# A change to a kernel

A Trainium2 kernel in raw Bass. Each change is traced through the code before it is run; then its result is given, and at the end why.

## The inputs

From the reference program:

~~~python
D_MODEL = 1024
BATCH = 1
SEQ = 256
DEPTH = 1
GRID_W = 64
CTX_LEN = 256
A_HEADS = 8
A_HEAD_DIM = 64
D_A = A_HEADS * A_HEAD_DIM
LORA_W = 64
LORA_A = 64
LORA_G = 128
B_HEADS = 8
B_HEAD_DIM = 64
D_B = B_HEADS * B_HEAD_DIM
WIN_H = 8
WIN_W = 16
N_EXPERTS = 16
N_GROUPS = 4
EXPERTS_PER_GROUP = N_EXPERTS // N_GROUPS
TOP_K = 2
D_EXPERT = 512
RMS_EPS = 1e-6
GN_EPS = 64e-5
IN_SPLITS = (D_A, D_A, D_A, 2 * LORA_W, 2 * LORA_A, LORA_G, D_B, D_B, D_B, D_MODEL, D_MODEL)
IN_COLS = sum(IN_SPLITS)
IN_OFFSETS = tuple(int(o) for o in np.cumsum(IN_SPLITS)[:-1])
DEPTH_2 = 2
HEAD_DIM = 64
POOL_WIDTH = D_MODEL // 4
POOL_WINDOWS = (2, 4, 8, 16)
N_POOL_GROUPS = len(POOL_WINDOWS)
POOL_GC = POOL_WIDTH // N_POOL_GROUPS
ATTN_WIDTH = D_MODEL - POOL_WIDTH
N_ATTN_HEADS = ATTN_WIDTH // HEAD_DIM
DIL_PATTERNS = ((128, 1), (512, 4), (2048, 16))
HEADS_PER_PATTERN = N_ATTN_HEADS // len(DIL_PATTERNS)
ROT_DIM = HEAD_DIM // 4
ROPE_THETA = 500000.0
BLK = 128
PLE_DIM = 256
def setup_inputs(seed=0):
    out = dict(first_inputs(seed))
    for name, value in second_inputs(seed + 1).items():
        if name != "x":
            out[name + "_2"] = value
    return out
def setup_inputs(seed=0):
    import zlib
    import numpy as np
    out = dict(_drawn_inputs(seed))
    spreads = {}
    factors = {'rw_w_lora_b': 5.422,
     'rw_k_k': 2.828,
     'rw_k_a': 3.783,
     'rw_ln_g': 3.91,
     'rw_ln_b': 7.392,
     'na_q_g': 8.0,
     'na_k_g': 8.0,
     'na_rpb': 3.584,
     'norm1_2': 5.631,
     'pool_scale_2': 5.9,
     'norm2_2': 8.029,
     'norm3_2': 200.0,
     'final_norm_2': 21.448,
     'p_2': 4.937,
     'w_gate_2': 7.021,
     'w_ple_2': 4.935}
    for name, (base, spread) in spreads.items():
        noise = np.random.default_rng([zlib.crc32(name.encode()), seed]).standard_normal(out[name].shape)
        drawn = base * np.exp(spread * noise) if base else spread * noise
        out[name] = jnp.asarray(drawn.astype(out[name].dtype))
    for name, factor in factors.items():
        out[name] = (out[name] * factor).astype(out[name].dtype)
    return out
~~~

## The kernel

This version passes the check below. Parts that the changes do not touch are left out, as marked.

~~~python
from contextlib import ExitStack
import itertools
import concourse.bass as bass
from concourse import mybir
F32 = mybir.dt.float32
F32R = mybir.dt.float32r
I32 = mybir.dt.int32
ALU = mybir.AluOpType
ACT = mybir.ActivationFunctionType
AX = mybir.AxisListType.X
P = 128
KB = 1024
def two_block_kernel(nc, a, out):
    T, D = a["x"].shape[1], a["x"].shape[2]
    KT = D // P
    NT = T // P
# ... lines 17 to 20 left out
    E = a["router_w"].shape[1]
# ... lines 22 to 1635 left out
    slotk = rtr.take("slotk", [P, NT, E])
# ... lines 1637 to 1650 left out
    slot1 = lr.take("slot1", [P, P])
# ... lines 1652 to 1654 left out
    pickd = [lr.take(f"pickd{i}", [P, NT, P], F32R) for i in range(2)]
# ... lines 1656 to 1667 left out
    X = {"fdone": s_macc, "fwh": s_mps, "fwl": s_mev, "gat": s_mread, "gaA": s_mrows, "gaV": s_mcolp, "hT": s_mask,
         "acc": s_yb, "tH": s_sig, "tL": s_rz, "G": s_unit, "mask": s_x, "cnt": s_bias[0], "idx": s_modw[3],
         "slots": s_gst[0], "rows": s_gst[1], "zrow": s_rt, "coll": s_qg, "u": sem("last_product_half"),
         "zero": sem("zero_row_made")}
    XB = {"fdone": N_MOD - 4, "fwh": N_MOD - 4, "fwl": N_MOD - 4, "gat": 4, "gaA": 4, "gaV": 5, "hT": 4, "acc": NT,
          "tH": 1, "tL": 1, "G": NW, "mask": 32, "cnt": 16 * 2 * H, "idx": 16, "slots": 64, "rows": 64, "zrow": 16,
          "coll": 64, "u": 0, "zero": 0}
    x_raw, x_raw0 = s_modw[0:NSLOT], (16 * (1 + (N_MOD - 4) // 2), 16 * (1 + (N_MOD - 4) // 2), 16)
    x_out, x_out0 = (s_rtd, s_bias[1]), (16, 16 * 2 * H)
    def since(name, n):
        return XB[name] + n
# ... lines 1679 to 1688 left out
    def merge_pool(pool):
# ... lines 1690 to 1703 left out
        pool.iota(slot1[:, :], pattern=[[1, P]], base=1, channel_multiplier=0, allow_small_or_imprecise_dtypes=True)
# ... lines 1705 to 1856 left out
            dve.wait_ge(s_ssq, 2 + t)
            dve.tensor_scalar(n2st[:, 2 + t:3 + t], n2st[:, t:t + 1], 1.0 / D, EPS, ALU.mult, ALU.add
                              ).then_inc(s_var, 1)
            dve.wait_ge(s_sqrt, 2 + t)
            dve.reciprocal(n2st[:, 6 + t:7 + t], n2st[:, 4 + t:5 + t])
            dve.drain()
            dve.scalar_tensor_tensor(out=htok[:, t, :], in0=xres[:, t, :], scalar=n2st[:, 6 + t:7 + t],
                                     in1=sc2[:, :], op0=ALU.mult, op1=ALU.mult)
            dve.drain()
        else:
            dve.tensor_tensor(htok[:, t, :], htok[:, t, :], sh2[:, :], ALU.add).then_inc(s_h, 1)
    def h2low_vector(dve, j):
        dve.wait_ge(s_hH, NU_T + j + 1)
        dve.tensor_tensor(hdst(act2L, j), bank3(j), hdst(act2H, j).bitcast(F32), ALU.subtract).then_inc(s_hL, 1)
    def route_vector(dve):
        x1_vector(dve, 1, 0)
        norm2_vector(dve, 0, 1)
        x1_vector(dve, 1, 1)
        norm2_vector(dve, 0, 2)
        norm2_vector(dve, 1, 1)
        norm2_vector(dve, 1, 2)
        for j in range(4):
            h2low_vector(dve, j)
        split_low(dve, n_w3(0))
        dve.wait_ge(M["scoT"], 1)
        dve.wait_ge(M["rank"], 1)
        dve.tensor_copy(sco[:, :, :], psum[:, 6, 0:NT * E].rearrange("p (t e) -> p t e", t=NT))
        dve.drain()
        step = lambda i: dve.drain()
        step(dve.tensor_tensor(sel[:, :, :], sco[:, :, :], rbias[:, :].unsqueeze(1).to_broadcast([P, NT, E]),
                               ALU.add))
        s4 = sel[:, :, :].rearrange("p t (g e) -> p (t g) e", e=GE)
        dve.tensor_tensor(pair[:, :, 0:3], s4[:, :, 0:3], s4[:, :, 1:4], ALU.add)
        dve.tensor_tensor(pair[:, :, 3:5], s4[:, :, 0:2], s4[:, :, 2:4], ALU.add)
        step(dve.tensor_tensor(pair[:, :, 5:6], s4[:, :, 0:1], s4[:, :, 3:4], ALU.add))
        step(dve.tensor_reduce(gs4[:, :, :].rearrange("p t g -> p (t g)"), pair[:, :, :], AX, ALU.max))
        def first_max(mask, vals, ranks, n):
            tmp = tmpr[:, :, 0:n]
            step(dve.tensor_reduce(mx1[:, :], vals, AX, ALU.max))
            step(dve.tensor_tensor(tmp, vals, bc(mx1[:, :], n), ALU.is_equal))
            step(dve.tensor_tensor(tmp, tmp, ranks, ALU.mult))
            step(dve.tensor_reduce(mx1[:, :], tmp, AX, ALU.max))
            step(dve.tensor_tensor(mask, ranks, bc(mx1[:, :], n), ALU.is_equal))
        first_max(gmask[:, :, :], gs4[:, :, :], rank4[:, :, :], NG)
        g16 = gmask[:, :, :].rearrange("p t g -> p (t g)")
        s16 = s4
        step(dve.tensor_tensor(s16, s16, bc(g16, GE), ALU.mult))
        step(dve.tensor_scalar(g16, g16, -NEG, NEG, ALU.mult, ALU.add))
        step(dve.tensor_tensor(s16, s16, bc(g16, GE), ALU.add))
        first_max(oh[:, 0, :, :], sel[:, :, :], rank16[:, :, :], E)
        step(dve.scalar_tensor_tensor(out=sel[:, :, :].rearrange("p t e -> p (t e)"),
                                      in0=oh[:, 0, :, :].rearrange("p t e -> p (t e)"), scalar=4 * NEG,
                                      in1=sel[:, :, :].rearrange("p t e -> p (t e)"),
                                      op0=ALU.mult, op1=ALU.add))
        first_max(oh[:, 1, :, :], sel[:, :, :], rank16[:, :, :], E)
        dve.tensor_tensor(picked[:, :, :], oh[:, 0, :, :], oh[:, 1, :, :], ALU.add)
        dve.drain().then_inc(X["mask"], 1)
        step(dve.tensor_tensor(gate[:, :, :], picked[:, :, :], sco[:, :, :], ALU.mult))
        step(dve.tensor_reduce(mx1[:, :], gate[:, :, :], AX, ALU.add))
        step(dve.reciprocal(mx1[:, :], mx1[:, :]))
        step(dve.tensor_tensor(gate[:, :, :], gate[:, :, :], bc(mx1[:, :], E), ALU.mult))
        order_vector(dve)
    def by_place(x):
        return x.unsqueeze(1).to_broadcast([P, E, E])
    def order_vector(dve):
        def step(ins):
            dve.drain()
        dve.wait_ge(X["cnt"], since("cnt", 1))
        step(dve.scalar_tensor_tensor(out=keys[:, :], in0=psum[:, 5, 0:E], scalar=float(E), in1=rev[:, :],
                                      op0=ALU.mult, op1=ALU.add))
        step(dve.tensor_tensor(perm[:, :, :], by_place(keys[:, :]), bc(keys[:, :], E), ALU.is_gt))
        step(dve.tensor_reduce(rank[:, :], perm[:, :, :], AX, ALU.add))
        step(dve.tensor_tensor(perm[:, :, :], by_place(rank[:, :]), bc(eid[:, :], E), ALU.is_equal))
        step(dve.tensor_tensor(tmpe[:, :, :], perm[:, :, :], by_place(eid[:, :]), ALU.mult))
        step(dve.tensor_reduce(keys[:, :], tmpe[:, :, :], AX, ALU.add))
        dve.tensor_copy(idxi[:, :], keys[:, :])
        dve.drain().then_inc(X["idx"], 1)
        step(dve.tensor_copy(posn[:, :, :], psum[:, 5, E:3 * E].rearrange("p (t e) -> p t e", t=NT)))
        step(dve.scalar_tensor_tensor(out=posv[:, :, :], in0=posn[:, :, :], scalar=1.0, in1=picked[:, :, :],
                                      op0=ALU.add, op1=ALU.mult))
# ... lines 1937 to 1942 stand in the diff
            dve.drain()
        for t in range(NT):
            step(dve.tensor_tensor(tmpe[:, :, :], perm[:, :, :], by_place(gate[:, t, :]), ALU.mult))
            step(dve.tensor_reduce(gater[:, t, :], tmpe[:, :, :], AX, ALU.add))
        none = float(row_of(NLIST + 1))
        step(dve.tensor_scalar(keys[:, :], rank[:, :], 2.5, None, ALU.is_gt))
        step(dve.scalar_tensor_tensor(out=keys[:, :], in0=rank[:, :], scalar=E - 1.5, in1=keys[:, :],
                                      op0=ALU.is_lt, op1=ALU.mult))
        step(dve.tensor_tensor(perm[:, :, :], perm[:, :, :], bc(startp[:, :], E), ALU.mult))
        step(dve.tensor_reduce(base_r[:, :], perm[:, :, :].rearrange("p r e -> p e r"), AX, ALU.add))
        over_t = lambda x: x.unsqueeze(1).to_broadcast([P, NT, E])
        step(dve.tensor_tensor(posn[:, :, :], posn[:, :, :], over_t(base_r[:, :]), ALU.add))
        step(dve.tensor_tensor(posn[:, :, :], posn[:, :, :], over_t(keys[:, :]), ALU.mult))
        for c in range(2):
            step(dve.tensor_tensor(posv[:, :, :], oh[:, c, :, :], posn[:, :, :], ALU.mult))
            step(dve.tensor_reduce(rowf[:, NT * c:NT * c + NT], posv[:, :, :], AX, ALU.add))
            step(dve.tensor_tensor(posv[:, :, :], oh[:, c, :, :], gate[:, :, :], ALU.mult))
            step(dve.tensor_reduce(gsel[:, NT * c:NT * c + NT], posv[:, :, :], AX, ALU.add))
        step(dve.tensor_scalar(rowf[:, :], rowf[:, :], none, None, ALU.add))
        dve.tensor_copy(rowi[:, :], rowf[:, :])
        dve.drain().then_inc(X["rows"], 1)
    def route_tensor(pe):
        for j in range(4):
            t, half = j // 2, j % 2
            pe.wait_ge(s_h, NU_T // 2 + t + 1)
            for c in range(4):
                i = pe.transpose(psum[:, j, P * c:P * (c + 1)],
                                 htok[:, t, P * (4 * half + c):P * (4 * half + c + 1)], ident[:, :])
            i.then_inc(s_hT, 1)
        n = L2 * 3 * KT
        pe.wait_ge(B["g_in"], 16 * 3 * L2)
        pe.transpose(psum[:, 5, 0:n], grow[:, :], ident[0:n, 0:n]).then_inc(B["gT"], 1)
        pe.wait_ge(s_hL, NU_T + 4)
        pe.wait_ge(M["rL"], 1)
        for k in range(KT):
            i = three_pass(pe, psum[0:E, 4, 0:T], rwH[:, k, :], rwL[:, k, :], act2H[:, k, :], act2L[:, k, :],
                           k == 0, k == KT - 1)
        i.then_inc(M["logit"], 1)
    PLW = 256
    WINS = (2, 4, 8, 16)
    AW = D - PLW
    H2 = AW // HD
    DIL = (1, 4, 16)
    STEPS_BACK = 128
    ZW = PLW + 3 * AW
    RH = HD // 4 // 2
    c2 = Region(free_off + 51 * KB + 512, FREE - 51 * KB - 512)
    band = c2.take("band", [P, 4, NT, T])
    cmask = c2.take("cmask", [P, 3, 3 * P])
    cs_t = c2.take("cs_t", [P, 2, NT, RH])
    invf = c2.take("invf", [P, RH])
    posi = c2.take("posi", [P, NT], I32)
    posf = c2.take("posf", [P, NT])
    ang = c2.take("ang", [P, NT, RH])
    kint = c2.take("kint", [P, NT, RH], I32)
    kflt = c2.take("kflt", [P, NT, RH])
    g2r = Region(gap2, 8 * KB)
    cnt = g2r.take("cnt", [P, 4, T])
    dint = g2r.take("dint", [P, 3 * P], I32)
    dand = g2r.take("dand", [P, 3 * P], I32)
    C = {name: sem("c2_" + name) for name in ("vec", "done", "sin", "pos_in", "ang", "iota")}
    def const2_pool(pool):
        pool.wait_ge(s_wdone, n_w3(NLIST) + 1)
        pool.iota(cnt[:, :, :], pattern=[[0, 4], [1, T]], base=1, channel_multiplier=0,
                  allow_small_or_imprecise_dtypes=True)
        pool.iota(dint[:, 0:P], pattern=[[-1, P]], base=2 * T, channel_multiplier=1)
        pool.iota(dint[:, P:3 * P], pattern=[[-1, 2 * P]], base=2 * T + P, channel_multiplier=1)
        for i in range(RH):
            pool.memset(invf[:, i:i + 1], float(500000.0 ** (-2.0 * i / (2 * RH))))
        pool.drain().then_inc(C["iota"], 1)
        for t in range(NT):
            pool.dma_start(posi[:, t:t + 1], a["positions_2"][0, P * t:P * (t + 1)].unsqueeze(1)
                           ).then_inc(C["pos_in"], 16)
        pool.wait_ge(C["vec"], 1)
        for g, w in enumerate(WINS):
            for st in range(NT):
                b = band[:, g, st, :]
                pool.tensor_copy(b, cnt[:, g, :])
                pool.drain()
                pool.affine_select(out=b, in_=b, compare_op=ALU.is_ge, fill=0.0, base=-P * st,
                                   pattern=[[1, T]], channel_multiplier=-1)
                pool.drain()
                pool.affine_select(out=b, in_=b, compare_op=ALU.is_ge, fill=0.0, base=P * st + w - 1,
                                   pattern=[[-1, T]], channel_multiplier=1)
                pool.drain()
                pool.tensor_tensor(b[:, P * st:P * (st + 1)], b[:, P * st:P * (st + 1)], ident[:, :],
                                   ALU.subtract)
        for g in range(3):
# ... lines 2031 to 2046 left out
    def masks_vector(dve):
        for g in range(3):
# ... lines 2049 to 2051 left out
            dve.tensor_scalar(cmask[:, g, :], dand[:, :], 0, None, ALU.is_equal)
# ... lines 2053 to 2106 left out
    def place(i):
        return LIST_PLACES[i - 1] if listed(i) else E - 1 - i
    def slots_of(i):
        return slots_at(place(i))
    def row_of(i):
        return sum(slots_of(x) for x in range(1, i))
    def tiles_of(i):
        return 1 if listed(i) else NT
    def rows_in(i):
        return slots_of(i) if listed(i) else P
    def load_halves(sp, n, src):
        k = src.shape[1]
        dst = RAW[n % NSLOT][:, :].rearrange("p (k n) -> p k n", n=src.shape[2])
        for h in range(2):
            if h == 0 and n - NSLOT >= H0:
                sp.wait_ge(X["fdone"], since("fdone", n - NSLOT - H0 + 1))
            else:
                sp.wait_ge(s_wdone, n - NSLOT + 1)
            ks = slice(k // 2 * h, k // 2 * (h + 1))
            sp.dma_start(dst[:, ks, :], src[:, ks, :]).then_inc(s_raw[n % NSLOT] if h else x_raw[n % NSLOT], 16)
    def high_half(act, n, h):
        if h == 0:
            act.wait_ge(x_raw[n % NSLOT], x_raw0[n % NSLOT] + 16 * ((n - H0) // NSLOT + 1))
        else:
            act.wait_ge(s_raw[n % NSLOT], 16 * (n // NSLOT + 1))
        ps = part(h, 2, 4096)
        act.activation(WH[n % NSLOT][:, ps], RAW[n % NSLOT][:, ps], ACT.Copy).then_inc(s_wh if h else X["fwh"], 1)
    def low_half(dve, n, h):
        if h == 0:
            dve.wait_ge(X["fwh"], since("fwh", n - H0 + 1))
        else:
            dve.wait_ge(s_wh, n + 1)
        ps = part(h, 2, 4096)
        dve.tensor_tensor(WL[n % NSLOT][:, ps], RAW[n % NSLOT][:, ps], WH[n % NSLOT][:, ps].bitcast(F32),
                          ALU.subtract).then_inc(s_wl if h else X["fwl"], 1)
    def both_high(act, n):
        high_half(act, n, 0)
        high_half(act, n, 1)
    def both_low(dve, n):
        low_half(dve, n, 0)
        low_half(dve, n, 1)
    def half_here(pe, n, h):
        if n < H0 or h == 1:
            pe.wait_ge(s_wl, n + 1)
        else:
            pe.wait_ge(X["fwl"], since("fwl", n - H0 + 1))
    def moe_sync(sp):
        def fixed(name):
            return a[name][0][0].rearrange("(k p) n -> p k n", p=P)
        def chosen(name, e):
            return a[name][0][bass.ds(e, 1)].rearrange("o (k p) n -> p (o k) n", p=P)
        load_panel(sp, n_w1(0), fixed("moe_w1"))
        load_panel(sp, n_w3(0), fixed("moe_w3"))
        load_panel(sp, n_w2(0), fixed("moe_w2"))
        sp.wait_ge(X["idx"], since("idx", 1))
        before = None
        for i in range(1, E):
            j = place(i)
            e = sp.value_load(idxi[0:1, j:j + 1], min_val=0, max_val=E - 1)
            load_halves(sp, n_w1(i), chosen("moe_w1", e))
            if i > 1:
                load_halves(sp, n_w2(i - 1), chosen("moe_w2", before))
            load_halves(sp, n_w3(i), chosen("moe_w3", e))
            before = e
        load_halves(sp, n_w2(E - 1), chosen("moe_w2", before))
    def list_pool(pool, g):
        if g >= 2:
            pool.wait_ge(X["gat"], since("gat", 4 * (g - 1)))
        for i in GROUPS[g]:
            j, c = place(i), column_of(i)
            n = P - c if i == GROUPS[g][-1] else slots_of(i)
            for t in range(NT):
                ins = pool.tensor_scalar(pickd[g % 2][:, t, c:c + n], slot1[:, 0:n], slotk[:, t, j:j + 1], None,
                                         ALU.is_equal)
        ins.then_inc(X["G"], 1)
    def lists_pool(pool):
        pool.memset(startp[:, :], 0.0)
        pool.drain()
        for i in range(1, NLIST + 1):
            pool.memset(startp[:, place(i):place(i) + 1], float(row_of(i) - row_of(NLIST + 1)))
        pool.wait_ge(s_h, NU_T // 2 + 2)
        pool.drain()
        pool.memset(ybuf[0][0:1, :], 0.0).then_inc(X["zero"], 1)
# ... lines 2190 to 2196 stand in the diff
                list_pool(pool, 3)
            elif next_group(i - 1) is not None and next_group(i - 1) + 2 < len(GROUPS):
                list_pool(pool, next_group(i - 1) + 2)
            n = slots_of(i)
            pool.wait_ge(X["acc"], since("acc", i + 1))
            pool.dma_start(yrows[row_of(i):row_of(i) + n, :], ybuf[i % 2][0:n, :]).then_inc(x_out[i % 2], 16)
        pool.wait_ge(X["rows"], since("rows", 1))
        pool.wait_ge(X["gat"], since("gat", 4 * len(GROUPS)))
        pool.wait_ge(X["zrow"], since("zrow", 16))
        for b in range(2):
            pool.wait_ge(x_out[b], x_out0[b] + 16 * (NLIST // 2))
        for c in range(TOPK * NT):
            pool.indirect_dma_start(out=coll[:, c, :], out_offset=None, in_=yrows[:, :],
                                    in_offset=bass.IndirectOffsetOnAxis(ap=rowi[:, c:c + 1], axis=0)
                                    ).then_inc(X["coll"], 16)
    def tokens_high(act):
        for t in range(NT):
            act.wait_ge(s_h, NU_T // 2 + t + 1)
            act.activation(htH[:, t, :], htok[:, t, :], ACT.Copy).then_inc(X["tH"], 1)
    def tokens_low(dve, t):
        dve.wait_ge(X["tH"], since("tH", t + 1))
        dve.wait_ge(s_hT, NU_T + 4)
        dve.tensor_tensor(htL[:, t, :], htok[:, t, :], htH[:, t, :].bitcast(F32), ALU.subtract).then_inc(X["tL"], 1)
    def gather_banks(g):
        return (6, 7, 0, 1) if g == 0 else (1, 3, 6, 7)
    def gather_tensor(pe, g, b0, b1):
        if b0 == 0:
            pe.wait_ge(X["G"], since("G", g + 1))
            pe.wait_ge(X["tL"], since("tL", NT))
            if g == 1:
                pe.wait_ge(X["acc"], since("acc", 1))
        for b in range(b0, b1):
            for x in range(2):
                k = 2 * b + x
                for w, ht in enumerate((htH, htL)):
                    at = P * (2 * x + w)
                    for t in range(NT):
                        ins = pe.matmul(psum[:, gather_banks(g)[b], at:at + P], ht[:, t, P * k:P * (k + 1)],
                                        pickd[g % 2][:, t, :], start=(t == 0), stop=(t == NT - 1))
            ins.then_inc(X["gat"], 1)
    def gathered(g, b):
        return gact[g % 2][:, 2 * b:2 * b + 2, :, :].rearrange("p k w n -> p (k w) n")[:, :, 0:columns_of(g)]
    def gather_out(g, b):
        return psum[:, gather_banks(g)[b], :].rearrange("p (q n) -> p q n", n=P)[:, :, 0:columns_of(g)]
    def gather_scalar(act, g, b):
        act.wait_ge(X["gat"], since("gat", 4 * g + b + 1))
        act.activation(gathered(g, b), gather_out(g, b), ACT.Copy).then_inc(X["gaA"], 1)
    def gather_vector(dve, g, b):
        dve.wait_ge(X["gat"], since("gat", 4 * g + b + 1))
        dve.tensor_copy(gathered(g, b), gather_out(g, b)).then_inc(X["gaV"], 1)
    def rows_of(i, k, t):
        if listed(i):
            tile, c, n = gact[group_of(i) % 2], column_of(i), slots_of(i)
            return tile[:, k, 0, c:c + n], tile[:, k, 1, c:c + n]
        ts = slice(P * t, P * (t + 1))
        return act2H[:, k, ts], act2L[:, k, ts]
    def panel_of(n, k):
        return tuple(w[n % NSLOT][:, :].rearrange("p (k n) -> p k n", k=k) for w in (WH, WL))
    def inner_tensor(pe, i, n, bank, after=None):
        wh, wl = panel_of(n, KT)
        for k in range(KT):
            if k % (KT // 2) == 0:
                half_here(pe, n, k // (KT // 2))
            for t in range(tiles_of(i)):
                aH, aL = rows_of(i, k, t)
                ins = three_pass(pe, psum[0:rows_in(i), bank + t, :], aH, aL, wh[:, k, :], wl[:, k, :], k == 0,
                                 k == KT - 1)
            if k == KT // 2 - 1 and n >= H0:
                ins.then_inc(X["fdone"], 1)
            if k == KT // 2 - 1 and after is not None:
                after(pe)
        ins.then_inc(s_wdone, 1)
    def gate_tensor1(pe, i, after=None):
        if i > 0:
            pe.wait_ge(M["silu"], i)
        if listed(i):
            pe.wait_ge(X["gaA"], since("gaA", 2 * (group_of(i) + 1)))
            pe.wait_ge(X["gaV"], since("gaV", 2 * (group_of(i) + 1)))
        inner_tensor(pe, i, n_w1(i), 0, after=after)
    def scores_tensor(pe):
# ... lines 2277 to 2280 left out
    def counts_tensor(pe):
        pe.wait_ge(X["mask"], since("mask", 1))
# ... lines 2283 to 2299 left out
    def outer_tensor(pe, i):
# ... lines 2301 to 2303 left out
        if i > 0:
            pe.wait_ge(X["acc"], since("acc", i))
# ... lines 2306 to 2317 left out
    def moe_tensor(pe):
# ... lines 2319 to 2325 left out
        pe.wait_ge(X["gaA"], since("gaA", 1))
        pe.wait_ge(X["gaV"], since("gaV", 1))
# ... lines 2328 to 2353 left out
        pe.wait_ge(X["acc"], since("acc", E - 1))
# ... lines 2355 to 2375 left out
    def hidden_scalar(act, i):
        for t in range(tiles_of(i)):
            act.wait_ge(X["hT"], since("hT", turned(i) + t + 1))
# ... lines 2379 to 2381 left out
    def rows_scalar(act, i):
        act.wait_ge(s_wdone, n_w2(i) + 1)
        if i == 2:
            act.wait_ge(X["zrow"], since("zrow", 16))
# ... lines 2386 to 2390 left out
    def moe_scalar(act):
# ... lines 2392 to 2399 left out
        silu_scalar(act, 1)
        gather_scalar(act, 1, 0)
        gather_scalar(act, 1, 2)
        for i in range(1, E - 1):
            if listed(i - 1):
                rows_scalar(act, i - 1)
            both_high(act, n_w1(i + 1))
            high_half(act, n_w2(i), 0)
            hidden_scalar(act, i)
            high_half(act, n_w2(i), 1)
            silu_scalar(act, i + 1)
            if next_group(i) is not None:
                gather_scalar(act, next_group(i), 0)
                gather_scalar(act, next_group(i), 2)
            both_high(act, n_w3(i + 1))
            if i == E - 2:
                const2_scalar(act)
        both_high(act, n_w2(E - 1))
        for t in range(NT):
            act.wait_ge(X["hT"], since("hT", turned(E - 1) + t + 1))
            act.activation(hidH[:, :, P * t:P * (t + 1)], bank3(2 + t), ACT.Copy).then_inc(M["hH2"], 1)
        split_high(act, NB)
        split_high(act, NB + 1)
    def product_vector(dve, i):
        m, n = rows_in(i), tiles_of(i)
        dve.wait_ge(s_wdone, n_w3(i) + 1)
        dve.wait_ge(M["silu"], i + 1)
        dve.tensor_tensor(hidt[0:m, 0:n, :], psum[0:m, 2:2 + n, :], sgt[0:m, 0:n, :], ALU.mult).then_inc(M["hid"], 1)
    def hidden_vector(dve, i):
        dve.wait_ge(M["hH2"], i + 1)
        for t in range(tiles_of(i)):
            ts = slice(P * t, P * t + rows_in(i))
            ins = dve.tensor_tensor(hidL[:, :, ts], bank3(2 + t)[:, :, 0:rows_in(i)], hidH[:, :, ts].bitcast(F32), ALU.subtract)
        ins.then_inc(M["hL2"], 1)
    def gate_of(i, t):
        return gate[:, t, 0:1] if i == 0 else gater[:, t, place(i):place(i) + 1]
    def dense_vector(dve, i):
        dve.wait_ge(s_wdone, n_w2(i) + 1)
        for t in range(NT):
            y = psum[:, 4 + 2 * t:6 + 2 * t, :].rearrange("p b n -> p (b n)")
            if i == 0:
                dve.tensor_scalar(accm[:, t, :], y, gate_of(i, t), None, ALU.mult)
            else:
                dve.scalar_tensor_tensor(out=accm[:, t, :], in0=y, scalar=gate_of(i, t), in1=accm[:, t, :],
                                         op0=ALU.mult, op1=ALU.add)
        dve.drain().then_inc(X["acc"], 1)
    def collect_vector(dve):
        dve.wait_ge(X["coll"], since("coll", 16 * TOPK * NT))
        for c in range(TOPK):
            for t in range(NT):
                m = NT * c + t
                dve.scalar_tensor_tensor(out=accm[:, t, :], in0=coll[:, m, :], scalar=gsel[:, m:m + 1],
                                         in1=accm[:, t, :], op0=ALU.mult, op1=ALU.add)
            dve.drain()
    def moe_vector(dve):
        for t in range(NT):
            tokens_low(dve, t)
        split_low(dve, n_w2(0))
        product_vector(dve, 0)
        gather_vector(dve, 0, 1)
        hidden_vector(dve, 0)
        both_low(dve, n_w1(1))
        gather_vector(dve, 0, 3)
        rows_vector(dve)
        both_low(dve, n_w3(1))
        dense_vector(dve, 0)
        gather_vector(dve, 1, 1)
        gather_vector(dve, 1, 3)
        low_half(dve, n_w1(2), 0)
        for i in range(1, E - 1):
            if i - 1 > NLIST:
                dense_vector(dve, i - 1)
            product_vector(dve, i)
            low_half(dve, n_w1(i + 1), 1)
            low_half(dve, n_w2(i), 0)
            hidden_vector(dve, i)
            low_half(dve, n_w2(i), 1)
            if next_group(i) is not None:
                gather_vector(dve, next_group(i), 1)
                gather_vector(dve, next_group(i), 3)
# ... lines 2480 to 2487 stand in the diff
                dve.drain()
                dve.tensor_tensor(xres[:, :, :], xres[:, :, :], accm[:, :, :], ALU.add)
                dve.drain()
            for const in CONST2.get(i, ()):
                const(dve)
        dve.wait_ge(s_wdone, n_w2(E - 2) + 1)
        for t in range(NT):
            dve.scalar_tensor_tensor(out=accm[:, t, :],
                                     in0=psum[:, 4 + 2 * t:6 + 2 * t, :].rearrange("p b n -> p (b n)"),
                                     scalar=gate_of(E - 2, t), in1=mg5[:, :], op0=ALU.mult, op1=ALU.mult)
        dve.drain().then_inc(X["acc"], 1)
        dve.wait_ge(M["silu"], E)
        dve.wait_ge(X["u"], since("u", 1))
        last_product(dve, 0)
        both_low(dve, n_w2(E - 1))
        dve.wait_ge(M["hH2"], E)
        last_hidden(dve, 0)
        dve.wait_ge(s_wdone, n_w3(E - 1) + 1)
        last_product(dve, 1)
        cosines_vector(dve)
        dve.wait_ge(M["hH2"], E + 1)
        last_hidden(dve, 1)
        dve.drain()
        dve.tensor_tensor(xres[:, :, :], xres[:, :, :], accm[:, :, :], ALU.add)
        dve.drain()
        split_low(dve, NB)
        dve.wait_ge(B["gcol"], 1)
        last_vector(dve, 0, 0)
        last_vector(dve, 0, 1)
        low_part(dve, NB + 1, 0, 4)
        turn_vector(dve, 0, 0, 0, 0)
        turn_vector(dve, 0, 0, 0, 1)
        last_vector(dve, 1, 0)
        last_vector(dve, 1, 1)
        for i in range(1, 4):
            low_part(dve, NB + 1, i, 4)
    def last_product(dve, t):
        dve.tensor_tensor(hidt[:, t, :], psum[:, 2 + t, :], sgt[:, t, :], ALU.mult).then_inc(M["hid"], 1)
    def last_hidden(dve, t):
        ts = slice(P * t, P * (t + 1))
        dve.tensor_tensor(hidL[:, :, ts], bank3(2 + t), hidH[:, :, ts].bitcast(F32), ALU.subtract
                          ).then_inc(M["hL2"], 1)
    def last_vector(dve, t, c):
        if (t, c) == (1, 1):
            dve.wait_ge(s_wdone, n_w2(E - 1) + 1)
        else:
            dve.wait_ge(M["w2"], 2 * t + c + 1)
        cs = slice(PW * c, PW * (c + 1))
        dve.scalar_tensor_tensor(out=accm[:, t, cs], in0=psum[:, 4 + 2 * t + c, :], scalar=gate_of(E - 1, t),
                                 in1=mg5[:, cs], op0=ALU.mult, op1=ALU.mult)
        dve.drain()
        dve.tensor_tensor(xres[:, t, cs], xres[:, t, cs], accm[:, t, cs], ALU.add).then_inc(B["xr"], 1)
    CONST2 = {NLIST + 1: (counts_vector, masks_vector), NLIST + 2: (angles_vector,)}
    NB = NM + 3 * E
    FF = a["w_up_2"].shape[2]
    NQ = FF // PW
    NW2 = ZW // PW
    J_OUT = NW2
    J_UP0 = J_OUT + 2
    J_GATE = J_UP0 + 2 * NQ
    LP = J_GATE + 2
    def j_up(q):
        return J_UP0 if q == 0 else J_UP0 + 2 * q - 1
    def j_down(q):
        return J_UP0 + 2 * q + (2 if q < NQ - 1 else 1)
    aa = Region(act_off, 32 * KB)
    actAH = aa.take("actA_high", [P, KT, T], F32R)
    actBH = aa.take("actB_high", [P, KT, T], F32R)
    actAL = aa.take("actA_low", [P, KT, T], F32R)
    actBL = aa.take("actB_low", [P, KT, T], F32R)
    l1 = Region(free_off, 20 * KB)
    z2 = l1.take("z2", [P, NT, ZW])
    l2r = Region(free_off + 20 * KB, 24 * KB)
    qT2 = l2r.take("qT2", [P, H2 // 2, T])
    kT2 = l2r.take("kT2", [P, H2 // 2, T])
    logit2 = l2r.take("logit2", [P, 2, 2 * T])
    prob2 = l2r.take("prob2", [P, 2, 2 * T])
    probT2 = l2r.take("probT2", [P, 2, 4, P])
    ptok = Region(free_off + 32 * KB, 4 * KB).take("ptok", [P, NT, PLW])
    rtmp = Region(free_off + 36 * KB, 4 * KB).take("rot_tmp", [P, 4, H2 * RH])
# ... lines 2568 to 3371 left out
~~~

## The check

Each version is built for the chip and then run in the instruction-level simulator with its race detector on. The run must end, and the outputs must be finite and agree with the reference within bounds. A version can fail by a data race, a semaphore race, a deadlock, NaN or inf, wrong values, a read of memory that it has not written, or a refusal by the build. The simulator fills memory that was never written with NaN and refuses most reads of bytes that still belong to an earlier tile. The race detector takes semaphore waits and drains, with what follows from them, as order. Queue order serves between TensorE's matmuls and transposes, except in the row-tile case below; on another engine it does not order a compute instruction's write after an earlier compute instruction's read, whatever the distance. It also counts as data races, when nothing orders them, two engines on one PSUM bank and 32-partition quadrant, reads included; two matmuls from different row tiles of one tiling mode into one bank and quadrant; and two Pool instructions in which different Q7 cores both read or both write the same 16 partitions, the cores being counted from each operand's start partition. A wait on an engine's compute instruction covers its earlier compute instructions. Most reads of SBUF or PSUM bytes last written under another tensor's name are refused, padding included.

## Change 1, to the kernel above

~~~diff
--- before.py
+++ after.py
@@ -1937,6 +1937,10 @@
         for t in range(NT):
             step(dve.tensor_tensor(tmpe[:, :, :], perm[:, :, :], by_place(posv[:, t, :]), ALU.mult))
             step(dve.tensor_reduce(slotk[:, t, :], tmpe[:, :, :], AX, ALU.add))
+        for t in range(NT):
+            j = place(1)
+            dve.tensor_scalar(pickd[0][:, t, :], slot1[:, :], slotk[:, t, j:j + 1], None, ALU.is_equal)
+        dve.drain().then_inc(X["G"], 1)
         dve.drain().then_inc(X["slots"], 1)
     def rows_vector(dve):
         def step(ins):
@@ -2190,7 +2194,7 @@
         pool.wait_ge(X["zero"], since("zero", 1))
         pool.dma_start(yrows[row_of(NLIST + 1):row_of(NLIST + 1) + 1, :], ybuf[0][0:1, :]).then_inc(X["zrow"], 16)
         pool.wait_ge(X["slots"], since("slots", 1))
-        for g in range(3):
+        for g in range(1, 3):
             list_pool(pool, g)
         for i in range(1, NLIST + 1):
             if i == 1:
@@ -2480,8 +2484,9 @@
             both_low(dve, n_w3(i + 1))
             if i < E - 2:
                 low_half(dve, n_w1(i + 2), 0)
+            if i == E - 3:
+                collect_vector(dve)
             if i == E - 2:
-                collect_vector(dve)
                 dve.wait_ge(M["v2_in"], 32)
                 for t in range(NT):
                     dve.tensor_tensor(accm[:, t, :], accm[:, t, :], mg5[:, :], ALU.mult)
~~~

### Trace

1. The hunks, in order.
 - `order_vector`: after the two `slotk` reduces, DVE writes `pickd[0][:, t, :]` for t = 0, 1 from `slot1` and `slotk[:, t, place(1)]`. A drain then raises `X["G"]`, and the old drain raises `X["slots"]`.
 - `lists_pool`: `for g in range(1, 3)`, so Pool no longer builds group 0.
 - `moe_vector`: `collect_vector` runs at i = E-3 = 13 instead of 14. It touches `accm`, `coll`, `gsel` and the wait on `X["coll"]`.

2. Operands of the new DVE instruction. `slot1` is [P, P], the output slice is [P, P] F32R, and the scalar is a [P, 1] column of `slotk`. All three come from the same kind of take as other SBUF tiles, and Pool reads and writes them, so none lies in PSUM. A pointer scalar is legal on VectorE. The Trainium skill (VectorE: DVE Perf Modes) says a same-engine read-after-write is not safe by queue order, above all for a pointer scalar. Here each reduce into `slotk` is wrapped in `step`, which issues `dve.drain()`, so t = 1 is drained before the first new read.

3. Does DVE write the same values as Pool did? In `list_pool`, a group whose only member is 1 has c = 0 and n = P - 0 = 128, so it writes the full width against `slot1[:, 0:128]` with j = place(1). The new code is identical in that case. If `GROUPS[0]` had two members, the second would lose its columns. `GROUPS` is left out, so the printed lines do not settle this. The rank tests `> 2.5` and `< E - 1.5` keep places 3 to 14, twelve listed experts. `rows_in` of an unlisted i gives place 2 for i = 13, 1 for 14 and 0 for 15, so NLIST = 12. Twelve lists bounded by rank need several groups, and the busiest could fill a 128-column group alone. No printed line contradicts a single member.

4. Semaphore G now has two incrementers. PE waits since 1 for g = 0 and 2 for g = 1. Could Pool's increment for g = 1 satisfy the first wait? Pool reaches `list_pool(pool, 1)` only after `pool.wait_ge(X["slots"], since("slots", 1))`, and DVE raises slots on a drain issued after the drain that raises G. The increments are therefore ordered DVE, then Pool g = 1, 2, 3, and on. The totals are unchanged, and `since("G", g + 1)` still matches.

5. Overwrites of `pickd[0]`. Group 2 uses it next, and `list_pool` with g = 2 waits for gat 4, the end of gather 0 on PE, plus slots, which covers the DVE write. Group 1 writes `pickd[1]` and never waited on group 0.

6. Who orders `slot1` before DVE? Pool's iota stands in `merge_pool`. DVE waits `M["rank"]` in `route_vector` before any routing work. The increment is in omitted lines, so whether it follows the `slot1` iota is not visible. `merge_pool` makes the constants, and its iota is far ahead of routing. Bytes formerly under `pickd[0]` are guarded for Pool by s_h, which DVE itself raises, by slots, also raised by DVE, and by Pool's own history. Only that last part depends on the hidden increment.

7. Can the earlier collect deadlock? At i = 13, DVE has passed `s_wdone` of n_w3(13). The load order is w1(13), w2(12), w3(13), so w2(12) is finished too. DVE has also passed hH2 14 in `hidden_vector(13)`, and ACT issues `hidden_scalar(13)` after `rows_scalar(act, 12)`. So the last listed rows are already issued, and Pool's wait for acc 13 (dense 0 plus 12 rows) can be met. Pool then needs `X["rows"]`, gat, zrow and x_out, none of which hangs on later DVE work.

8. `const2_pool` waits `C["vec"]`, and its DVE side, `counts_vector` and `masks_vector`, now comes after collect at i = 13. If Pool ran `const2_pool` before `lists_pool`, it would wait n_w3(12), which needs the lists, so the unchanged kernel could not work. It must follow the indirect DMAs, and no cycle forms.

9. Arithmetic of the move. At 13, `accm` holds dense 0, and collect adds the listed experts and ends each c with a drain. At i = 14, `dense_vector(13)` adds expert 13 and ends in `dve.drain().then_inc(X["acc"], 1)`. The product with `mg5` follows at the end of that trip. The same terms are scaled, with only the rounding order changed. RAW on `accm` is closed at both joints by drains. `coll` is read only after the full 64 counts, i.e. all four DMAs, as the DMA page requires. `gsel` was written by DVE before the loop.

10. Weighing. The semaphore order and collect's dependencies close on printed lines. The riskiest new access is DVE's read of `slot1`, closed by `dve.wait_ge(M["rank"], 1)` provided its hidden increment follows the iota. Next is the single membership of group 0. The forecast is a pass.

Verdict before the run: it passes the check (chance of passing: 80 in 100).

### Result

The version failed with a data race.

~~~text
RaceCondition: Single-core race (core 0)
READ(startp_282) without proper synchronization with prior op WRITE(startp_282) which is Pool instruction #176, but this READ is only synchronized with Pool instructions through #171.
Prior Instruction I-1379 :  PL Memset out=[dt.float32@startp_282_set:[[16, 128], [1, 16]]] mode=Const constant=0 
Current Instruction I-4521 : DVE TensorTensor out=[dt.float32@perm_281_set:[[256, 128], [1, 256]]] in=[dt.float32@perm_281_set:[[256, 128], [1, 256]], dt.float32@startp_282_set:[[16, 128], [1, 16], [0, 16]]] op=AluOpType.mult 
~~~

## Trying a fix

The message pairs Pool's whole-tile `pool.memset(startp[:, :], 0.0)`, Pool instruction #176, with the DVE multiply of `perm` by `bc(startp[:, :], E)` in `rows_vector`. DVE is ordered only after Pool through #171. In the kernel before the change, Pool wrote `startp`, then ran `list_pool(pool, 0)` and raised `X["G"]`. PE waited for that before gather 0, and DVE waited for `X["gat"]` in `gather_vector(dve, 0, 1)` and `(dve, 0, 3)`, ahead of `rows_vector`. That chain covered the memset. With `range(1, 3)` and the new DVE increment of `X["G"]`, gather 0 waits for DVE alone. Step 4 matched the counts but missed this second use. A repair must supply a Pool-to-DVE edge after all `startp` memsets. `X["zero"]`, raised by Pool after them, gives it without delaying the gather behind group 1.

~~~diff
--- before.py
+++ after.py
@@ -1953,4 +1953,5 @@
         step(dve.scalar_tensor_tensor(out=keys[:, :], in0=rank[:, :], scalar=E - 1.5, in1=keys[:, :],
                                       op0=ALU.is_lt, op1=ALU.mult))
+        dve.wait_ge(X["zero"], since("zero", 1))
         step(dve.tensor_tensor(perm[:, :, :], perm[:, :, :], bc(startp[:, :], E), ALU.mult))
         step(dve.tensor_reduce(base_r[:, :], perm[:, :, :].rearrange("p r e -> p e r"), AX, ALU.add))
~~~

`X["zero"]` starts from base 0 and is raised once, by the Pool memset that follows the writes of `startp`, so the wait covers them all. Pool reaches it after `s_h`, which DVE raises in `norm2_vector` before routing, so no cycle forms. The new DVE reads of `slot1` stand earlier in DVE's order and were not reported. The remaining risk is another access in left-out lines that leaned on the old Pool edge, or a fault of the earlier collect. A pass is likely. Chance of passing: 84 in 100.

The patched version passed the check.

The run confirms that one wait on `X["zero"]` closes the race on `startp`, and it found no fault in the earlier `collect_vector`; the patched version was not run on a chip. The patch cures the fault and keeps every part of the change. DVE now holds the `perm` product until Pool has made the zero row, which comes just after the `startp` memsets. The wait could also stand earlier in `rows_vector`.

## Why change 1 failed

The rule that decides the case is the checker's: only waits and drains, with what follows from them, order two engines. The Trainium skill's architecture page says that engines synchronize only through semaphores and calls unsynced access a real hazard. Before the change, the order came indirectly, through Pool's own increment for group 0. The change took that order away and put none in its place, so a chip could read stale `startp` (not run).

The trace in hindsight. Step 4 stopped too soon, though its counts are right. It checked whether "Pool's increment for g = 1" could satisfy the first wait, found the counts right, and stopped there. It never asked which earlier Pool writes the old increment published. Step 6 asked that only for `slot1` and for the bytes formerly under `pickd[0]`, and no step visited `startp`, although its memsets stand at the head of `lists_pool` and its read stands in the printed body of `rows_vector`. Following `X["gat"]` back to `X["G"]` and then to its new raiser would have shown that this path no longer passes through Pool. Step 10 repeated the error by saying that the semaphore order closes on printed lines, and it ranked `slot1` as the riskiest access; the patched version keeps that read with no new wait before it and passes, so that suspicion was not the fault.

Step 3 credits `rows_in` with the places 2, 1 and 0; they come from `E - 1 - i` in `place`. Its count of twelve stands. Steps 7 and 9 found no fault in the earlier `collect_vector`, and the patched version passes with it at i = 13.

To carry over. When an increment moves from one engine to another, list every earlier read or write of the old engine that its waiters, and the engines waiting on those, relied on, and check that some wait still orders each one.
